# A change to a kernel

A Trainium2 kernel in raw Bass. Each change is traced through the code before it is run; then its result is given, and at the end why.

## The inputs

From the reference program:

~~~python
D_MODEL = 1024
BATCH = 1
SEQ = 1024
DEPTH = 1
HEAD = 64
RMS_EPS = 1e-6
A_WIDTH = D_MODEL
A_HEADS = A_WIDTH // HEAD
DECAY_LORA = 64
ICL_LORA = 64
GATE_LORA = 128
VRES_LORA = 32
A_COLS = 3 * A_WIDTH + DECAY_LORA + ICL_LORA + GATE_LORA
A_SPLITS = (A_WIDTH, 2 * A_WIDTH, 3 * A_WIDTH, 3 * A_WIDTH + DECAY_LORA, 3 * A_WIDTH + DECAY_LORA + ICL_LORA)
GN_EPS = 64e-5
DILATION_GROUPS = ((128, 1), (512, 4), (2048, 16))
B_HEADS_PER_GROUP = 4
B_HEADS = B_HEADS_PER_GROUP * len(DILATION_GROUPS)
B_WIDTH = B_HEADS * HEAD
B_OUT = B_HEADS_PER_GROUP * HEAD
B_COLS = 3 * B_WIDTH
DIL_BLOCK = 128
ROPE_THETA = 10000.0
C_WIDTH = D_MODEL
C_GROUPS = 8
C_CHUNK = 128
C_COLS = 2 * C_WIDTH
LN_EPS = 1e-5
N_BRANCHES = 3
GATE_COLS = N_BRANCHES * D_MODEL
IN_COLS = A_COLS + B_COLS + C_COLS + GATE_COLS
IN_SPLITS = (A_COLS, A_COLS + B_COLS, A_COLS + B_COLS + C_COLS)
N_GROUPS = 4
EXPERTS_PER_GROUP = 8
N_EXPERTS = N_GROUPS * EXPERTS_PER_GROUP
TOP_K = 2
~~~

The reference program's inputs, by name, type and shape:

~~~text
x: float32 [1, 1024, 1024]
norm_mix: float32 [1, 1024]
w_in: float32 [1, 1024, 10752]
mu_a: float32 [1, 3328]
w_decay0: float32 [1, 1024]
w_decay2: float32 [1, 64, 1024]
a0: float32 [1, 1024]
a2: float32 [1, 64, 1024]
g2: float32 [1, 128, 1024]
k_k: float32 [1, 1024]
k_a: float32 [1, 1024]
r_k: float32 [1, 16, 64]
lnx_w: float32 [1, 1024]
lnx_b: float32 [1, 1024]
vres_mu: float32 [0, 32]
vres_w1: float32 [0, 1024, 32]
vres_w2: float32 [0, 32, 1024]
vres_b: float32 [0, 1024]
sgu_ln_w: float32 [1, 1024]
sgu_ln_b: float32 [1, 1024]
sgu_ws: float32 [1, 8, 128, 128]
sgu_bs: float32 [1, 8, 128]
gate_b: float32 [1, 3, 1024]
w_pa: float32 [1, 1024, 1024]
w_pb: float32 [1, 256, 1024]
w_pc: float32 [1, 1024, 1024]
w_out: float32 [1, 1024, 1024]
norm_ffn: float32 [1, 1024]
router_grp: float32 [1, 1024, 4]
router_grp_b: float32 [1, 4]
router_exp: float32 [1, 1024, 32]
router_exp_b: float32 [1, 32]
moe_w1: float32 [1, 32, 1024, 512]
moe_w3: float32 [1, 32, 1024, 512]
moe_w2: float32 [1, 32, 512, 1024]
norm_final: float32 [1024]
~~~

## The kernel

This version passes the check below. Parts that the changes do not touch are left out, as marked.

~~~python
from contextlib import ExitStack
import concourse.bass as bass
from concourse import mybir
import numpy as np
F32 = mybir.dt.float32
I32 = mybir.dt.int32
U32 = mybir.dt.uint32
U8 = mybir.dt.uint8
ALU = mybir.AluOpType
ACT = mybir.ActivationFunctionType
AX = mybir.AxisListType
ds = bass.ds
P = 128
T = 1024
D = 1024
KT = D // P
NT = T // P
HALF = 512
HEAD = 64
A_WIDTH = D
PAIRS = A_WIDTH // P
CH = 64
# ... lines 23 to 32 left out
WIDE_UNITS = (*range(LEAD_UNITS), LAST_WINDOW, SIDE_UNITS - 1)
# ... lines 34 to 54 left out
N_EXPERTS = N_GROUPS * PER_GROUP
FF = D // 2
# ... lines 57 to 67 left out
RING = 10
# ... lines 69 to 72 left out
PE_TILES = (0, 2, 4, 6)
# ... lines 74 to 95 left out
def level_masks():
    t, s = np.meshgrid(np.arange(P), np.arange(P), indexing="ij")
# ... lines 98 to 102 left out
    return np.stack(masks).astype(np.float32)
LEVELS = 6
def constants():
    c = {}
    p = np.arange(P)
    row, col = np.meshgrid(p, p, indexing="ij")
    same = row // CH == col // CH
# ... lines 110 to 115 stand in the diff
    c["fold"] = (row % CH == col)[:, :CH]
    c["eye_block"] = np.tile(np.eye(GRID).reshape(1, -1), (P, 1))
    running = np.tile((np.arange(T) % CH != 0)[None], (P, 1))
    inv = (np.float32(10000.0) ** (-np.arange(0, HEAD, 2, dtype=np.float32) / np.float32(HEAD))).astype(np.float32)
    ang = (np.arange(T, dtype=np.float32)[None] * inv[:, None]).astype(np.float32)
    cos, sin = np.cos(ang), np.sin(ang)
    c["rope_cos"] = np.concatenate([cos] * 4)
    c["rope_sin"] = np.concatenate([-sin, sin, -sin, sin])
    prev = np.where(col >= row, 0, NEG)
    own = np.where(col <= row, 0, NEG)
    c["mask_two"] = np.concatenate([prev, own], 1)
    c["mask_pair"] = np.where((col <= row) & (row % 2 == col % 2), 0, NEG)
    c["before"] = row < col
    c["thresholds"] = np.tile((np.arange(8) * SLOTS)[None], (P, 1))
    c["block_start"] = np.tile((np.arange(UNITS + MAX_EXTRA + 1) * SLOTS)[None], (P, 1))
    c["slot_back"] = np.tile((np.arange(P) - SLOTS)[None], (P, 1))
    e = np.arange(N_EXPERTS)
    c["rank_key"] = np.tile((np.maximum(STATIC - e, 0) * 4 * T * N_EXPERTS - e)[None], (P, 1))
    c["rank_col"] = c["rank_key"][0][p % N_EXPERTS][:, None]
    c["expert_ids"] = np.tile(np.arange(N_EXPERTS)[None], (P, 1))
    c["extra_ids"] = np.tile(np.arange(MAX_EXTRA)[None], (P, 1))
    c["token_ids"] = p[:, None] + P * np.arange(NT)[None]
    c["causal"] = row <= col
    return {k: np.ascontiguousarray(v, dtype=np.float32) for k, v in c.items()} | {"running": running.astype(np.uint8)}
# ... lines 140 to 148 left out
    def after(self, name, i=0):
# ... lines 150 to 153 left out
    def sb(self, name, shape, dt=F32):
        return self.ctx.enter_context(self.nc.sbuf_tensor(f"{self.tag}_{name}", shape, dt))
# ... lines 156 to 166 left out
def norm_block(nc, k, x, table_rows, ident_d, hT, table, ident, xt, diag, junk, stat, warm, blank, rows, pp, next_loads, next_clears, next_products):
# ... lines 168 to 175 left out
    mean, rstd, scaled, moved = (k.sem(f"norm_{n}") for n in ("mean", "rstd", "scaled", "hT"))
    turned = k.sem("norm_turned")
    prow = pp[:, 4, 0:N_ROWS]
    def bank2(b):
        return pp[:, b:b + 2, :].rearrange("p a n -> p (a n)")
    with nc.Block() as block:
# ... lines 182 to 213 left out
        def _(dve):
# ... lines 215 to 219 left out
            def scale(t):
                dve.wait_ge(squares, t + 1)
                dve.tensor_scalar(stat[:, t, 1:2], stat[:, t, 0:1], 1.0 / D, RMS_EPS, ALU.mult, ALU.add).then_inc(mean, 1)
# ... lines 223 to 229 left out
                dve.tensor_scalar(diag[t % 2], ident[:, :], stat[:, t, 2:3], None, ALU.mult).then_inc(scaled, 1)
# ... lines 231 to 240 left out
        def _(pe):
# ... lines 242 to 247 left out
            for t in range(NT):
# ... lines 249 to 251 left out
                for kt in range(KT):
                    mm = pe.matmul(bank2(2 * (t % 2))[:, kt * P:(kt + 1) * P], xt[t][:, kt * P:(kt + 1) * P], diag[t % 2],
# ... lines 254 to 260 left out
def phase_rwkv(nc, x, table_rows, w_in, w_decay2, a2, g2, cd, hT, table, ident, ya_d, z_channel, z_token, blocks_g, blocks_t, blocks_n, w0, spare_w, w0_in):
    marks = []
    with ExitStack() as ctx:
        k = Kit(nc, "rwkv", ctx, marks)
        J = NCH // 2
        NG = 2
        GJ = J // NG
        M = 2 * J
        GM = M // NG
        one_bd = spare_w[:, 0, :]
# ... lines 271 to 276 stand in the diff
        lom = k.sb("lom", [P, 2])
        wt_kv = k.sb("wt_kv", [P, KT, P])
        wt = (w0, wt_kv[:, :, :], wt_kv[:, :, :])
        lw = k.sb("lw", [P, 3, P])
        omp = k.sb("omp", [P, 8 * N_PAIR])
        RA = k.sb("RA", [P, 3, T])
        kx, v, icl, pw, pinv, kk, sq, Y, y_out = (
            k.sb(n, [P, T]) for n in ("k", "v", "icl", "pw", "pinv", "kk", "sq", "Y", "y_out"))
        sig, Bh, Kh, cs = pinv, kk, sq, pw
        bonus = [k.sb(f"bonus{u}", [P, T]) for u in range(2)]
        plast = [k.sb(f"plast{u}", [P, NCH]) for u in range(2)]
        TT = k.sb("TT", [P, M, 7, CH])
        G = k.sb("G", [P, M, 2, CH])
        Tt = k.sb("Tt", [P, M, CH])
        Nt = k.sb("Nt", [P, M, CH])
        Xf = k.sb("Xf", [P, GM, CH])
        ET = k.sb("ET", [P, 2, GJ, CH])
        RH = k.sb("RH", [P, 2, GJ, CH])
        LY = k.sb("LY", [P, 2, 2, GJ, CH])
        Sf = k.sb("Sf", [P, 2, CH])
# ... lines 297 to 299 left out
        prod = Xf[:, :, :].rearrange("p m n -> p (m n)")[:, 0:GRID * GRID]
        HK = KT // 2
        TS = k.sb("TS", [P, 4, HK, HALF])
        T1, T2, T3, T4 = (TS[:, i, :, :] for i in range(4))
        side_raw = k.sb("side_raw", [P, KT, 2 * P])
        side_sum = k.sb("side_sum", [P, 3, HK, P])
        side_z = {n: k.sb(f"side_z{n}", [P, HALF]) for n in ("x", "e1", "e2")}
        scr = LY[:, :, :, :, :].rearrange("p c y j n -> p (c y j n)")
        pp = k.ps("pp", [P, 8, HALF])
        const_in = k.sem("const_in")
        lora_w_in = k.sem("lora_w_in")
        cleared = k.sem("cleared")
        lora_mm = k.sem("lora_mm")
# ... lines 313 to 325 left out
        diag_in = k.sem("diag_in")
        inv_out = k.sem("inv_out")
        inv_in = k.sem("inv_in")
# ... lines 329 to 338 stand in the diff
            return table[:, first + a * 8 + p:first + a * 8 + p + 1]
        def rest(a, p):
            return omp[:, a * 8 + p:a * 8 + p + 1]
        def chunked(ap):
            return ap.rearrange("p (c t) -> p c t", t=CH)
        def bank2(b):
            return pp[:, b:b + 2, :].rearrange("p a n -> p (a n)")
# ... lines 346 to 349 left out
        def over(ap, n):
            return ap.unsqueeze(1).to_broadcast([P, n, CH])
        def r_of(p):
            return RA[:, 2 * (p % 2), :]
        at = RA[:, 1, :]
        rn = at
# ... lines 356 to 388 left out
        def turn_bank(j):
            return 7 if j % 2 else 4
# ... lines 391 to 394 left out
        def lora(sp, j, p):
            src = (w_decay2, a2, g2)[j]
            rows = (slice(0, 64), slice(64, 128), slice(0, 128))[j]
            sp.dma_start(lw[rows, j, :], src[:, p * P:(p + 1) * P]).then_inc(lw_in[j], 16)
        def side_weights(sp, u):
# ... lines 400 to 406 stand in the diff
                sp.dma_start(dst, src).then_inc(const_in, 16)
            projection(sp, 1, 0)
            sp.wait_ge(cleared, 1)
# ... lines 410 to 426 left out
        flat = TT[:, :, :, :].rearrange("p m a n -> p (m a n)")
        xt = [flat[:, t * D:(t + 1) * D] for t in range(NT - 1)]
        spare = G[:, :, :, :].rearrange("p m a n -> p (m a n)")
        norm_block(nc, k, x, table_rows, cd["ident"], hT, table, ident, xt + [spare[:, 0:D]], [Y[:, u * P:(u + 1) * P] for u in range(2)], y_out[:, :],
# ... lines 431 to 433 left out
        def _(sp):
# ... lines 435 to 442 left out
            for p in range(PAIRS):
# ... lines 444 to 470 left out
                for src, dst in ((blocks_t, Tt), (blocks_n, Nt)):
                    for b in range(2 * BLOCKS):
                        rows, cols = b * GRID, b % BLOCKS * GRID
                        sp.dma_start(dst[rows:rows + GRID, :, cols:cols + GRID],
                                     src[b * M:(b + 1) * M, :, :].rearrange("m s t -> s m t")).then_inc(inv_in, 16)
                if p + 1 == PAIRS:
                    next_side(LAST_WINDOW + 1)
                if p >= 1:
                    sp.wait_ge(PM["g"], 2 * p)
                    lora(sp, 2, p)
                    sp.wait_ge(PV["Yg"], 2 * p)
# ... lines 482 to 485 left out
            sp.wait_ge(PV["Yg"], 2 * PAIRS)
# ... lines 487 to 492 left out
        def _(pe):
# ... lines 494 to 496 left out
                                   start=kt == 0, stop=kt == KT - 1)
                return mm
            def across(bank, lhsT, rhs, h):
# ... lines 500 to 506 stand in the diff
                return {"M1": (corner(u, 0, 0), B11), "M2": (corner(u, 0, 1), B21), "M3": (s4, B22), "M4": (corner(u, 1, 1), T4),
                        "M5": (s1, T1), "M6": (s2, T2), "M7": (s3, T3)}[name]
            def ready(u, name):
                wide = u in WIDE_UNITS
                if name == side_order(u)[0]:
# ... lines 512 to 514 left out
                    elif u:
# ... lines 516 to 563 left out
                    next(sides)
            def gap(p, g, i):
                if i or g or p + 1 == PAIRS:
# ... lines 567 to 576 stand in the diff
                pe.wait_ge(lw_in[0], 16 * p + 16)
                for h in range(2):
                    pe.wait_ge(PA["k"], 4 * p + 2 * h + 2)
                    across(5 + h, lw[:, 0, :], lo[:, 0, :], h).then_inc(PM["w"], 1)
            def lora_a(p):
                pe.wait_ge(lw_in[1], 16 * p + 16)
                for h in range(2):
                    pe.wait_ge(PA["sig"], 2 * p + h + 1)
                    across(5 + h, lw[:, 1, :], lo[:, 0, :], h).then_inc(PM["a"], 1)
            def project_r(p):
                pe.wait_ge(wt_in[0], 16 * p + 16)
                pe.wait_ge(PA["icl"], 2 * p + 2)
                if p >= 2:
                    pe.wait_ge(PV["Yv"], p - 1)
                for h in range(2):
                    project(5 + h, wt[0], h).then_inc(PM["r"], 1)
            def sum_kk(p):
                pe.wait_ge(PA["sq"], p + 1)
                for h in range(2):
                    pe.wait_ge(PA["r"], 4 * p + 2 * h + 2)
                    across(5 + h, one_bd, sq, h).then_inc(PM["kk"], 1)
# ... lines 598 to 602 left out
            def sum_rk(p):
                pe.wait_ge(PV["rk2"], p + 1)
                for h in range(2):
                    pe.wait_ge(PA["v"], 4 * p + 2 * h + 2)
                    across(5 + h, one_bd, rn, h).then_inc(PM["rk"], 1)
            def lora_g(p, banks=(5, 6)):
                pe.wait_ge(lw_in[2], 16 * p + 16)
                for h in range(2):
                    if p + 2 < PAIRS:
                        pe.wait_ge(PV["bonus"], 2 * p + h + 5)
# ... lines 613 to 630 stand in the diff
                lo_i = 0 if p % 2 == 0 else 1
                for name, n in (("rt", p + 1), ("at", 2 * p + 2), ("bt", p + 1), ("kt", p + 1)):
                    pe.wait_ge(PV[name], n)
                if 4 * p + jj >= 2:
                    pe.wait_ge(PV["UP"], 2 * (4 * p + jj - 1))
                    pe.wait_ge(PV["G"], 4 * p + jj - 1)
                if jj == 0 and p:
                    pe.wait_ge(PV["Y"], 2 * p)
                if jj == 1:
                    pe.wait_ge(side_dve, summed(LEAD_UNITS + 2 * p - 1, "C12"))
                for j in (2 * jj, 2 * jj + 1):
                    for b, x in enumerate((icl, kx)):
                        for h, c2 in ((0, 0), (1, 1), (0, 1), (1, 0)):
                            rows, tok = slice(h * CH, (h + 1) * CH), slice((2 * j + c2) * CH, (2 * j + c2 + 1) * CH)
                            col = (j % 2) * 256 + b * P
                            out = pp[c2 * CH:(c2 + 1) * CH, 2 * (jj % 2) + h, col:col + P]
                            mm = pe.matmul(out.rearrange("p (a t) -> p a t", a=2), x[rows, tok], RA[rows, lo_i:lo_i + 2, tok],
                                           start=True, stop=True)
                mm.then_inc(PM["gram"], 1)
            def turn(p, j):
                if j == 0:
                    pe.wait_ge(PV["Kh"], p + 1)
                    pe.wait_ge(PV["Bh"], p + 1)
                    pe.wait_ge(PV["vadd"], p + 1)
                    if p:
                        pe.wait_ge(PV["Sf"], NCH * p)
                if p + j == 0:
                    pe.wait_ge(side_dve, summed(LEAD_UNITS - 1, "C22"))
                if j == 1 and p:
                    pe.wait_ge(side_dve, summed(LEAD_UNITS + 2 * p - 1, "C12"))
                elif j == 1:
# ... lines 662 to 668 stand in the diff
                for c2 in range(2):
                    rows = slice(c2 * CH, (c2 + 1) * CH)
                    mm = pe.matmul(bank[rows, m, 0:n], lhsT[rows], rhs[rows], start=True, stop=True)
                return mm
            def z0(p, g):
                pe.wait_ge(PV["G"], 4 * p + 4)
                pe.wait_ge(PA["TT"], 8 * p + 8)
                if g:
                    pe.wait_ge(PA["Z0"], 2 * p + 1)
                else:
                    pe.wait_ge(PV["UP"], 8 * p + 8)
                for m in range(GM):
                    mm = by_half(units(3), m, G[:, g * GM + m, 1, :], TT[:, g * GM + m, 3, :])
                mm.then_inc(PM["Z0"], 1)
            def chunks(p, g):
# ... lines 684 to 688 left out
                else:
                    pe.wait_ge(PV["Sf"], 8 * n)
                for m in ms:
                    mm = by_half(units(0), m % GM, G[:, m, 0, :], Tt[:, m, :])
                mm.then_inc(PM["X4"], 1)
# ... lines 694 to 696 left out
                pe.wait_ge(PV["Xf"], 2 * n + 1)
                if n:
                    pe.wait_ge(PV["Y"], n)
                    pe.wait_ge(PA["LY"], n)
                for m in ms:
                    mm = by_half(units(1), m % GM, Nt[:, m, :], Xf[:, m % GM, :])
                mm.then_inc(PM["T4"], 1)
# ... lines 704 to 707 left out
                mm.then_inc(PM["N4"], 1)
                gap(p, g, 1)
                pe.wait_ge(PV["T4"], n + 1)
                for m in ms:
                    mm = by_half(units(0), m % GM, G[:, m, 0, :], Tt[:, m, :])
                mm.then_inc(PM["X5"], 1)
# ... lines 714 to 716 left out
                pe.wait_ge(PV["Xf"], 2 * n + 2)
                pe.wait_ge(PV["N4"], n + 1)
                for m in ms:
                    mm = by_half(units(2), m % GM, Xf[:, m % GM, :], Nt[:, m, :])
                mm.then_inc(PM["N5"], 1)
                gap(p, g, 3)
                pe.wait_ge(PV["N5"], n + 1)
                pe.wait_ge(PA["Z0"], 2 * p + 2)
                if n:
                    pe.wait_ge(PV["Sf"], 8 * n)
# ... lines 727 to 729 left out
                mm.then_inc(PM["UT"], 1)
# ... lines 731 to 738 left out
                mm.then_inc(PM["ER"], 1)
# ... lines 740 to 752 left out
                mm.then_inc(PM["LY"], 1)
                gap(p, g, 5)
                pe.wait_ge(PV["RH"], n + 1)
                pe.wait_ge(PA["LY"], n + 1)
                if g == 0:
                    pe.wait_ge(PV["S0"], p + 1)
                for i in range(2 * GJ):
                    c = 8 * g + i
                    j, c2 = i // 2, i % 2
                    if i or g:
                        pe.wait_ge(PV["Sf"], NCH * p + c)
                    for h in range(2):
                        rows = slice(h * CH, (h + 1) * CH)
                        mm = pe.matmul(pp[rows, 4 if c2 == 0 else 0, 0:CH], ET[rows, c2, j, :], Sf[rows, c % 2, :], start=True, stop=True)
                    mm.then_inc(PM["S"], 1)
                    for h in range(2):
                        rows = slice(h * CH, (h + 1) * CH)
                        mm = pe.matmul(pp[rows, 1, c2 * 256 + j * CH:c2 * 256 + (j + 1) * CH], Sf[rows, c % 2, :], RH[rows, c2, j, :],
                                       start=True, stop=True)
                    if i + 1 == 2 * GJ:
                        mm.then_inc(PM["Y"], 1)
# ... lines 774 to 782 left out
            side(16)
            sum_rk(0)
            side(4 * SIDE_STEPS * LEAD_UNITS - 16)
            for p in range(PAIRS):
# ... lines 787 to 794 stand in the diff
                    side(14)
                if p + 1 < PAIRS:
                    project_k(p + 1)
                    z0(p, 0)
# ... lines 799 to 809 left out
                else:
                    z0(p, 0)
                    sum_var(p - 1)
                    side(14)
# ... lines 814 to 820 stand in the diff
            side(4 * SIDE_STEPS - 4)
        @block.scalar
        def _(act):
            act.wait_ge(lora_dve, 1)
# ... lines 825 to 832 left out
            def shifted(name, dst, col, p):
                if p >= 2:
                    act.wait_ge(PV["Y"], 2 * p - 2)
                for h in range(2):
                    act.wait_ge(PM[name], 2 * p + h + 1)
                    act.activation(half(dst, h), pp[:, 5 + h, :], ACT.Copy, scale=rest(col, p)).then_inc(PA[name], 1)
# ... lines 839 to 841 left out
            def gates(p):
# ... lines 843 to 848 left out
                if p:
                    act.wait_ge(PM["gram"], 4 * p)
# ... lines 851 to 853 left out
            def squares(p):
                if p:
                    act.wait_ge(PM["turn"], 8 * p)
# ... lines 857 to 864 left out
                act.wait_ge(PV["kmax"], 2 * p + 2)
                act.activation(sq[:, :], sq[:, :], ACT.Sqrt).then_inc(PA["root"], 1)
            def yroot(p):
# ... lines 868 to 874 stand in the diff
            def side_copy(u, name, dst, stored):
                act.wait_ge(side_mm, side_product(u, name) + 1)
                if stored:
                    act.wait_ge(side_stored[dst], 16 * stored)
                act.activation(side_z[dst][:, :], pp[:, side_bank(u, name), :], ACT.Copy).then_inc(side_copied, 1)
            def side_store(u, src, tile, h):
                col, row = side_place(u)
                if row is None:
                    at_col = u // SIDE_KINDS * 2 * P + tile * P
                    dst = z_token[h * HALF:(h + 1) * HALF, at_col:at_col + P].rearrange("(t p) n -> p t n", p=P)
                    act.dma_start(dst, side_z[src][:, :].rearrange("p (t n) -> p t n", t=4)).then_inc(side_stored[src], 16)
                else:
                    act.dma_start(z_channel[row + tile * P:row + (tile + 1) * P, h * HALF:(h + 1) * HALF],
                                  side_z[src][:, :]).then_inc(side_stored[src], 16)
# ... lines 889 to 970 left out
            for p in range(PAIRS):
# ... lines 972 to 978 left out
                if p + 1 < PAIRS:
# ... lines 980 to 987 left out
                    if p:
                        act.wait_ge(PV["RH"], 2 * p)
# ... lines 990 to 995 left out
                    act.wait_ge(PM["turn"], 8 * p + 8)
                    act.wait_ge(PV["bonus"], 2 * p + 2)
# ... lines 998 to 1015 left out
        def _(pool):
            for p in range(PAIRS):
                if p:
                    pool.wait_ge(PM["UT"], 2 * p)
                    pool.wait_ge(PV["N5"], 2 * p)
# ... lines 1021 to 1023 left out
        def _(dve):
# ... lines 1025 to 1032 left out
            dve.tensor_tensor(T4, B21, T2, ALU.subtract).then_inc(tsums, 1)
            for j in range(2):
                dve.wait_ge(lora_act, j + 3)
                for h in range(2):
                    n = HALF - h
                    toks = slice(h * HALF + 1, h * HALF + 1 + n)
# ... lines 1039 to 1045 stand in the diff
                done[0] += 1
                assert summed(u, name) == done[0], (u, name)
                ins.then_inc(side_dve, 1)
# ... lines 1049 to 1065 left out
            def side_add(u, name):
                dst, product, after = {"C11": ("x", "M1" if u not in WIDE_UNITS else "M2", "x"), "F": ("e1", "M5", "e1"),
# ... lines 1068 to 1074 left out
            def add_shift(name, mark, dst, p):
                dve.wait_ge(PA[name], 4 * p + 4)
                dve.tensor_tensor(dst[:, 1:T], dst[:, 1:T], scr[:, 1:T], ALU.add).then_inc(PV[mark], 1)
            def keys(p):
                add_shift("k", "kadd", kx, p)
                dve.wait_ge(PV["kadd"], p + 1)
                if p:
                    dve.wait_ge(PM["turn"], 8 * p)
                dve.tensor_scalar(kk[:, :], kx[:, :], column(K_K, p), None, ALU.mult).then_inc(PV["kk"], 1)
                dve.wait_ge(PA["sig"], 2 * p + 2)
                if p:
# ... lines 1086 to 1088 left out
                    dve.wait_ge(PV["at"], 2 * p)
                dve.tensor_tensor_scan(cs[:, :], running[:, :], sig[:, :], 0.0, ALU.mult, ALU.add).then_inc(PV["cs"], 1)
                dve.wait_ge(PA["icl"], 2 * p + 2)
                if p:
                    dve.wait_ge(PM["rk"], 2 * p)
# ... lines 1094 to 1099 left out
            def norms(p):
                for h in range(2):
                    dve.wait_ge(PM["kk"], 2 * p + h + 1)
# ... lines 1103 to 1111 left out
            def scaled(p):
# ... lines 1113 to 1117 left out
                    dve.tensor_tensor(half(bonus[p % 2], h), pp[:, 5 + h, :], half(v, h), ALU.mult).then_inc(PV["bonus"], 1)
# ... lines 1119 to 1127 left out
                dve.tensor_copy(plast[p % 2][:, :].unsqueeze(2), chunked(pw[:, :])[:, :, CH - 1:CH]).then_inc(PV["pl"], 1)
                dve.wait_ge(PV["kt"], p + 1)
                dve.wait_ge(PV["kn"], p + 1)
                dve.tensor_tensor(chunked(Kh[:, :]), chunked(kx[:, :]), last, ALU.mult).then_inc(PV["Kh"], 1)
# ... lines 1132 to 1134 left out
                dve.scalar_tensor_tensor(out=chunked(at)[:, :, 1:CH], in0=chunked(kk[:, :])[:, :, 1:CH], scalar=-1.0,
                                         in1=chunked(pw[:, :])[:, :, 0:CH - 1], op0=ALU.mult,
                                         op1=ALU.mult).then_inc(PV["at"], 1)
                dve.tensor_scalar(chunked(at)[:, :, 0:1], chunked(kk[:, :])[:, :, 0:1], -1.0, None,
                                  ALU.mult).then_inc(PV["at"], 1)
                yield
                dve.tensor_tensor(icl[:, :], kk[:, :], icl[:, :], ALU.mult).then_inc(PV["b"], 1)
# ... lines 1142 to 1146 left out
                dve.wait_ge(PV["at"], 2 * p + 2)
                dve.tensor_tensor(chunked(Bh[:, :]), chunked(icl[:, :]), last, ALU.mult).then_inc(PV["Bh"], 1)
            def masks(p, jj):
                n = 4 * p + jj
                dve.wait_ge(PM["gram"], n + 1)
                if jj == 0 and p:
                    dve.wait_ge(PM["N5"], 2 * p)
                    dve.wait_ge(PM["X5"], 2 * p)
                    dve.wait_ge(PM["Z0"], 2 * p)
                    dve.wait_ge(PM["LY"], 2 * p)
                    dve.wait_ge(diag_out, 16 * 2 * BLOCKS * p)
                b0 = 2 * (jj % 2)
                both = pp[:, b0:b0 + 2, :].rearrange("p a n -> p (a n)").rearrange("p (m b a t) -> p a m b t", m=4, b=2, a=2)
                r_i = p % 2
                ms = slice(4 * jj, 4 * jj + 4)
                strict8 = strict.unsqueeze(1).unsqueeze(1).to_broadcast([P, 4, 2, CH])
                upto8 = upto.unsqueeze(1).to_broadcast([P, 4, CH])
                dve.tensor_tensor(G[:, ms, :, :], both[:, 1 - r_i, :, :, :], strict8, ALU.mult).then_inc(PV["G"], 1)
                for b in range(2):
                    dve.tensor_tensor(TT[:, ms, 5 + b, :], both[:, r_i, :, b, :], upto8, ALU.mult).then_inc(PV["UP"], 1)
            def invert(p):
# ... lines 1168 to 1171 left out
                for i in range(1, GRID):
                    left = tb[:, 0:i, 0:i].rearrange("p s q -> p q s")
                    right = gb[:, 0:i, i:i + 1].rearrange("p s o -> p o s").to_broadcast([P, i, i])
# ... lines 1175 to 1177 left out
                    dve.tensor_tensor(out, left, right, ALU.mult).then_inc(PV["step"], 1)
                    dve.wait_ge(PV["step"], n + 1)
                    dve.tensor_reduce(tb[:, i, 0:i], out, AX.X, ALU.add).then_inc(PV["step"], 1)
# ... lines 1181 to 1190 stand in the diff
            def inverse_deviation(p):
                dve.wait_ge(PA["yroot"], p + 1)
                dve.reciprocal(y_out[:, :], y_out[:, :]).then_inc(PV["Yp"], 1)
            def finish(p):
                dve.wait_ge(PV["Yp"], p + 1)
                dve.tensor_tensor(Y[:, :], Y[:, :], y_out[:, :], ALU.mult).then_inc(PV["Yn"], 1)
                dve.wait_ge(PV["Yn"], p + 1)
                dve.tensor_scalar(Y[:, :], Y[:, :], column(LNX_W, p), column(LNX_B, p), ALU.mult, ALU.add).then_inc(PV["Yl"], 1)
            def gated(p):
                dve.wait_ge(PV["Yl"], p + 1)
                dve.tensor_tensor(Y[:, :], Y[:, :], bonus[p % 2][:, :], ALU.add).then_inc(PV["Yb"], 1)
                yield
                dve.wait_ge(PV["Yb"], p + 1)
                for h in range(2):
                    dve.wait_ge(PM["g"], 2 * p + h + 1)
                    dve.tensor_tensor(half(y_out, h), half(Y, h), pp[:, 5 + h if p + 1 < PAIRS else 3 * h, :], ALU.mult).then_inc(PV["Yg"], 1)
# ... lines 1207 to 1220 left out
            def chunks(p, g, other):
# ... lines 1222 to 1227 left out
                dve.wait_ge(PM["X4"], n + 1)
                if n:
                    dve.wait_ge(PM["N5"], n)
                dve.tensor_tensor(Xf[:, :, :], units(0), over(lfold[:, 0, :], GM), ALU.mult).then_inc(PV["Xf"], 1)
# ... lines 1232 to 1234 left out
                dve.wait_ge(PM["T4"], n + 1)
                dve.tensor_tensor(Tt[:, ms, :], Tt[:, ms, :], units(1), ALU.add).then_inc(PV["T4"], 1)
                dve.wait_ge(PM["N4"], n + 1)
                dve.tensor_tensor(Nt[:, ms, :], Nt[:, ms, :], units(2), ALU.add).then_inc(PV["N4"], 1)
                between(1)
                side_add(u, "C11")
                dve.wait_ge(PM["X5"], n + 1)
                dve.tensor_tensor(Xf[:, :, :], units(0), over(lfold[:, 1, :], GM), ALU.mult).then_inc(PV["Xf"], 1)
                between(1)
                dve.wait_ge(PM["N5"], n + 1)
                dve.wait_ge(PV["N4"], n + 1)
                dve.tensor_tensor(Nt[:, ms, :], Nt[:, ms, :], units(2), ALU.add).then_inc(PV["N5"], 1)
                if n:
                    dve.wait_ge(PM["S"], 8 * n)
                    dve.wait_ge(PM["Y"], n)
                ends = plast[p % 2][:, 8 * g:8 * g + 8].rearrange("p (j c) -> p c j", c=2).unsqueeze(3).to_broadcast([P, 2, GJ, CH])
                dve.wait_ge(PV["pl"], p + 1)
                dve.tensor_tensor(ET[:, :, :, :], fold.unsqueeze(1).unsqueeze(1).to_broadcast([P, 2, GJ, CH]), ends,
                                  ALU.mult).then_inc(PV["diag"], 1)
                between(3)
                dve.wait_ge(PM["ER"], n + 1)
                dve.wait_ge(PV["diag"], n + 1)
                both = pp[:, 0:2, :].rearrange("p c (j a n) -> p c j a n", j=GJ, a=2)
                dve.tensor_tensor(ET[:, :, :, :], ET[:, :, :, :], both[:, :, :, 0, :], ALU.add).then_inc(PV["E"], 1)
                toks = r_of(p)[:, g * HALF:(g + 1) * HALF].rearrange("p (j c t) -> p c j t", j=GJ, c=2)
                dve.tensor_tensor(RH[:, :, :, :], both[:, :, :, 1, :], toks, ALU.add).then_inc(PV["RH"], 1)
                if g == 0:
                    dve.memset(Sf[:, 0, :], 0.0).then_inc(PV["S0"], 1)
                dve.wait_ge(PA["LY"], n + 1)
                for i in range(2 * GJ):
                    c = 8 * g + i
                    j, c2 = i // 2, i % 2
                    dve.wait_ge(PM["S"], NCH * p + c + 1)
                    dve.tensor_tensor(Sf[:, (c + 1) % 2, :], pp[:, 4 if c2 == 0 else 0, 0:CH], LY[:, c2, 0, j, :],
                                      ALU.add).then_inc(PV["Sf"], 1)
                    if i in (1, 3):
                        side_add(u, "F" if i == 1 else "C22")
                dve.wait_ge(PM["Y"], n + 1)
                if g == 0 and p:
                    dve.wait_ge(PV["Yb"], p)
                    dve.wait_ge(PV["Yg"], 2 * p)
                out = Y[:, g * HALF:(g + 1) * HALF].rearrange("p (j c t) -> p c j t", j=GJ, c=2)
                dve.tensor_tensor(out, pp[:, 1, :].rearrange("p (c j t) -> p c j t", c=2, j=GJ), LY[:, :, 1, :, :],
                                  ALU.add).then_inc(PV["Y"], 1)
# ... lines 1279 to 1297 left out
                pass
            for name in ("C11", "F", "C22", "C12"):
                side_add(1, name)
# ... lines 1301 to 1308 stand in the diff
                if p + 1 < PAIRS:
                    keys(p + 1)
                    if p:
                        variance(p - 1)
                    invert(p)
                    receive(p + 1)
# ... lines 1315 to 1325 left out
                    side_add(LAST_WINDOW, "C22")
                    side_add(LAST_WINDOW, "C12")
                other = beside(p)
                for g in range(NG):
# ... lines 1330 to 1336 stand in the diff
            inverse_deviation(PAIRS - 1)
            finish(PAIRS - 1)
            side_add(SIDE_UNITS - 1, "F")
# ... lines 1340 to 1348 left out
def phase_qkv(nc, w_in, w_pc, w0, w0_in, z_u, z_v, ws, bs, ln_w, ln_b, cd, hT, ident, QK, VS, yC, y_extra, rows):
    with ExitStack() as ctx:
# ... lines 1351 to 1354 left out
        HK = KT // 2
# ... lines 1356 to 1365 left out
        pp = k.ps("pp", [P, 8, HALF])
        w_s = [k.sem(f"w_s{u}") for u in range(4)]
        wv_s = [k.sem(f"wv_s{g}") for g in range(3)]
        const_in = k.sem("const_in")
# ... lines 1370 to 1374 left out
        sums = k.sem("sums")
# ... lines 1376 to 1388 left out
        V = {n: k.sem(f"dve_{n}") for n in ("sin", "cos", "rot", "stats", "mean", "eps", "rstd", "norm", "w", "b", "bias", "out")}
# ... lines 1390 to 1394 left out
        T1, T2, T3, T4 = (yC[:, 2 * i:2 * i + 2, :].rearrange("p a n -> p (a n)").rearrange("p (k n) -> p k n", k=HK) for i in range(4))
        tiles = [w[:, 0, :, :], w[:, 1, :, :]] + [wv[:, :, :].rearrange("p k n -> p (k n)")[:, u * KT * P:(u + 1) * KT * P]
                                                  .rearrange("p (k n) -> p k n", k=KT) for u in range(2)]
        def bank2(b):
            return pp[:, b:b + 2, :].rearrange("p a n -> p (a n)")
# ... lines 1400 to 1488 left out
            op(dve.tensor_tensor(T4, B21, T2, ALU.subtract), "T4")
# ... lines 1490 to 1578 left out
        def _(pe):
# ... lines 1580 to 1600 left out
            def values(n):
# ... lines 1602 to 1609 left out
                src = wv[:, :, :] if g == 1 else pair_values()
# ... lines 1611 to 1689 left out
    tiles = []
# ... lines 1691 to 1693 left out
def phase_attend(nc, cd, scratch, z_gate, w_pc, ya_d, QK, VS, ident, table, yA, yB, yC, mT, w_pa, w_pb, wp0, wp0_in, w0_in):
    with ExitStack() as ctx:
# ... lines 1696 to 1713 left out
        pp = k.ps("pp", [P, 8, HALF])
        const_in = k.sem("const_in")
# ... lines 1716 to 1723 left out
        S = k.sem("scores")
        PT = k.sem("turned")
        PV = k.sem("weighted")
# ... lines 1727 to 1855 left out
        def _(act):
            def queries(r):
                for u, n, group, j, windows, blk in pair(r):
                    if r:
                        act.wait_ge(S, n - 1)
                    src = moving_tokens(QK[:, group * 2:group * 2 + 2, :], group, j, blk)
# ... lines 1862 to 1889 left out
        def _(dve):
            dve.wait_ge(const_in, 32)
            def channel_gate(n):
                kt, h = n // 2, n % 2
                dst = mT[:, kt, h * HALF:(h + 1) * HALF]
# ... lines 1895 to 1964 left out
def phase_merge(nc, z_gates, w_pa, w_pb, yA, yB, table, mT, w_out, wo, wo_in, wp0, wp0_in, spare):
    with ExitStack() as ctx:
        k = Kit(nc, "merge", ctx)
        Q = KT // 2
        HK = KT // 2
        zg = [k.sb(f"zg{u}", [P, 2, T]) for u in range(2)]
        wp = [wp0] + [k.sb(f"wp{u}", [P, KT + 2, P]) for u in range(1, 4)]
        T1, T2, T3, T4 = (spare[:, i // 2, (i % 2) * HK * HALF:(i % 2 + 1) * HK * HALF].rearrange("p (k n) -> p k n", k=HK) for i in range(4))
# ... lines 1973 to 1975 left out
        pp = k.ps("pp", [P, 8, HALF])
# ... lines 1977 to 1995 left out
        def _(dve):
# ... lines 1997 to 2016 left out
            def gated(x, kt, h, b, name):
# ... lines 2018 to 2020 left out
                dst = mT[:, kt, columns(h)]
                op(dve.tensor_tensor(dst, dst, x, ALU.add), f"add{name}")
                marks[kt, h] = marks[f"add{name}"]
            def gated_bank(bank, kt, h, b, name):
# ... lines 2025 to 2029 left out
                dst = mT[:, kt, columns(h)]
# ... lines 2031 to 2041 left out
            op(dve.tensor_tensor(T4, B21, T2, ALU.subtract), "T4")
# ... lines 2043 to 2081 left out
        def _(sp):
# ... lines 2083 to 2090 left out
            def gates_in(q):
                for u in range(2):
                    if q:
                        sp.wait_ge(V, marks[f"multPB{2 * u + 1}{q - 1}"])
                    src = z_gates[0:2 * D, :].rearrange("(b k p) t -> p b k t", b=2, p=P)[:, :, 2 * q + u, :]
# ... lines 2096 to 2160 left out
def phase_out(nc, x, wr_g, wr_e, rb_g, rb_e, norm_ffn, cd, mT, wo, wo_in, free, ident, x2_d, h2_d, nf,
              slot_u, wts, unit_i, extra_i, tok_u, moe):
    with ExitStack() as ctx:
# ... lines 2164 to 2185 left out
        sums = k.sb("sums", [P, NT, 3])
# ... lines 2187 to 2203 left out
        pp = k.ps("pp", [P, 8, HALF])
# ... lines 2205 to 2227 left out
        def bank2(b):
            return pp[:, b:b + 2, :].rearrange("p a n -> p (a n)")
# ... lines 2230 to 2232 left out
        def _(dve):
# ... lines 2234 to 2263 left out
                dve.tensor_scalar(st[u][:, 1:2], st[u][:, 0:1], 1.0 / D, RMS_EPS, ALU.mult, ALU.add).then_inc(V.mark("mean"), 1)
# ... lines 2265 to 2288 left out
            E = N_EXPERTS
# ... lines 2290 to 2386 left out
        def _(pe):
# ... lines 2388 to 2393 left out
            def turn(t):
# ... lines 2395 to 2454 left out
                act.wait_ge(V.sem, V.after("mean", t))
# ... lines 2456 to 2474 left out
def phase_experts(nc, moe, w_d, h2_d, y_d, x2_d, x2, nf, ident, tok_u, unit_i, extra_i, slot_u, wts, norm_final, out, spare):
    with ExitStack() as ctx:
# ... lines 2477 to 2485 left out
        pp = k.ps("pp", [P, 8, HALF])
# ... lines 2487 to 2499 left out
        M = k.steps("more_pe", ["turn", "w1", "w3", "w2"])
# ... lines 2501 to 2503 left out
        nf_in, spread, summed, added, squares, mean, roots, rstd, scaled, stored = (
# ... lines 2505 to 2510 left out
        diag = [[spare[:, j, i * P:(i + 1) * P] for j in range(2)] for i in range(len(PE_TILES))]
        block = ctx.enter_context(nc.Block())
        def bank2(b):
            return pp[:, b:b + 2, :].rearrange("p a n -> p (a n)")
# ... lines 2515 to 2538 left out
        def _(sp):
            for i, (w, r) in enumerate(loads):
# ... lines 2541 to 2545 left out
                dst = ring[i % RING].rearrange("p (k n) -> p k n", k=KT if w != "w2" else FF // P)
# ... lines 2547 to 2575 left out
                pool.wait_ge(M.sem, M.after("turn", i - 1))
# ... lines 2577 to 2591 left out
        def _(pe):
            def turn(n):
# ... lines 2594 to 2599 left out
            def up(w, bank, done, n):
# ... lines 2601 to 2603 left out
                for kt in range(KT):
                    for h in range(many):
                        at = slice(h * rows, h * rows + rows)
# ... lines 2607 to 2616 left out
            def lower(n):
# ... lines 2618 to 2623 left out
                for c in range(2):
                    for j in range(FF // P):
                        for h in range(many):
                            at = slice(h * rows, h * rows + rows)
# ... lines 2628 to 2771 left out
                dve.wait_ge(M.sem, M.after("turn", i))
# ... lines 2773 to 2803 left out
def program(nc, d, c, out):
    with ExitStack() as ctx:
# ... lines 2806 to 2814 left out
        with ExitStack() as mixers:
# ... lines 2816 to 2821 left out
            with ExitStack() as attention:
                ka = Kit(nc, "att", attention)
                QK = ka.sb("QK", [P, 2 * B_WIDTH // P, T])
# ... lines 2825 to 2830 left out
            with ExitStack() as weights:
# ... lines 2832 to 2844 left out
                def fetch(engine, i):
                    w, rank = expert_loads()[0][i]
                    dst = ring[i].rearrange("p (k n) -> p k n", k=KT if w != "w2" else FF // P)
# ... lines 2848 to 2881 left out
~~~

## The check

Each version is built for the chip and then run in the instruction-level simulator with its race detector on. The run must end, and the outputs must be finite and agree with the reference within bounds. A version can fail by a data race, a semaphore race, a deadlock, NaN or inf, wrong values, a read of memory that it has not written, or a refusal by the build. The simulator fills memory that was never written with NaN and refuses most reads of bytes that still belong to an earlier tile.

## Change 1, to the kernel above

~~~diff
--- before.py
+++ after.py
@@ -110,6 +110,7 @@
     c["ident"] = np.eye(P)
     c["ones"] = np.ones((P, P))
     c["ones_bd"] = same
+    c["centre"] = (p[:, None] % CH == np.arange(CH)[None]) - 1.0 / HEAD
     c["below"] = p[:, None] % CH < np.arange(CH + 1)[None]
     lm = level_masks()
     c["level_fold"] = (lm[:, :, :CH] + lm[:, :, CH:]).transpose(1, 0, 2).reshape(P, -1)
@@ -271,6 +272,7 @@
         below = k.sb("below", [P, CH + 1])
         strict, upto = below[:, 0:CH], below[:, 1:CH + 1]
         fold = spare_w[:, 1, 0:CH]
+        centre = spare_w[:, 1, CH:P]
         lfold = k.sb("lfold", [P, 2, CH])
         running = k.sb("running", [P, T], U8)
         lo = k.sb("lo", [P, 2, T])
@@ -329,10 +331,10 @@
         blank = k.sem("blank")
         def sems(tag, names):
             return {n: k.sem(f"{tag}_{n}") for n in names.split()}
-        PM = sems("pe", "k w a r v kk rk g mean var gram turn Z0 X4 T4 N4 X5 N5 UT ER LY S Y")
+        PM = sems("pe", "k w a r v kk rk g var gram turn Z0 X4 T4 N4 X5 N5 UT ER LY S Y")
         PA = sems("act", "k r v sig icl sq P Pinv root yroot yq TT Z0 U LY")
         PV = sems("dve", "kadd kk cs ka kf radd rk2 vadd kmax rp kn kt pl Kh rt at b bt Bh bonus G UP step nb "
-                         "Xf T4 N4 N5 diag E RH S0 Sf Y Yc Yv Yp Yn Yl Yb Yg")
+                         "Xf T4 N4 N5 diag E RH S0 Sf Y Yv Yp Yn Yl Yb Yg")
         mu = ROWS["mu_a"][0]
         first = ROWS["w_decay0"][0]
         def column(a, p):
@@ -400,7 +402,7 @@
             sp.dma_start(raw_of(u), weight_columns(w_in, side_place(u)[0], 2 * P)).then_inc(side_w_in[u == 1], 16)
         def first_loads(sp):
             sp.dma_start(side_raw[:, :, :], weight_columns(w_in, 3 * A_WIDTH, 2 * P)).then_inc(lora_w_in, 16)
-            for dst, src in ((one_bd, cd["ones_bd"]), (below[:, :], cd["below"]), (fold, cd["fold"]),
+            for dst, src in ((one_bd, cd["ones_bd"]), (below[:, :], cd["below"]), (fold, cd["fold"]), (centre, cd["centre"]),
                              (lfold[:, :, :].rearrange("p l n -> p (l n)"), cd["level_fold"][:, 4 * CH:6 * CH]),
                              (tb[:, :, :].rearrange("p a b -> p (a b)"), cd["eye_block"]),
                              (running[:, :], cd["running"])):
@@ -500,7 +502,7 @@
                 return pe.matmul(pp[:, bank, :], lhsT, half(rhs, h), start=True, stop=True)
             for j in range(2):
                 lora_down(pe, j, 1, range(KT))
-            pe.wait_ge(const_in, 6 * 16)
+            pe.wait_ge(const_in, 7 * 16)
             B11, B21, B22 = hT[:, 0:HK, 0:HALF], hT[:, HK:KT, 0:HALF], hT[:, HK:KT, HALF:T]
             def factors(u, name):
                 s1, s2, s3, s4 = sums_of(u)
@@ -567,10 +569,10 @@
                     side(4)
             def project_k(p):
                 pe.wait_ge(wt_in[1], 16 * p + 16)
-                if p == 1:
-                    pe.wait_ge(PV["bonus"], 2)
-                if p >= 2:
-                    pe.wait_ge(PV["Yc"], p - 1)
+                if p in (1, 2):
+                    pe.wait_ge(PV["bonus"], 2 * p)
+                if p >= 3:
+                    pe.wait_ge(PV["Yg"], 2 * p - 4)
                 for h in range(2):
                     project(5 + h, wt[1], h).then_inc(PM["k"], 1)
             def lora_w(p):
@@ -613,18 +615,12 @@
                     elif p + 1 < PAIRS:
                         pe.wait_ge(PV["Yv"], p + 1)
                     across(banks[h], lw[:, 2, :], lo[:, 1, :], h).then_inc(PM["g"], 1)
-            def sum_mean(p):
-                pe.wait_ge(PV["Y"], 2 * p + 2)
-                for h in range(2):
-                    if p:
-                        pe.wait_ge(PV["Yg"], 2 * p - 1 + h)
-                    elif h == 0:
-                        pe.wait_ge(PV["bonus"], 4)
-                    across(5 + h, one_bd, Y, h).then_inc(PM["mean"], 1)
             def sum_var(p):
                 pe.wait_ge(PA["yq"], p + 1)
                 if p + 2 < PAIRS:
                     pe.wait_ge(PA["icl"], 2 * (p + 2) + 2)
+                else:
+                    pe.wait_ge(PV["Yg"], 2 * p)
                 for h in range(2):
                     across(5 + h, one_bd, y_out, h).then_inc(PM["var"], 1)
             def grams(p, jj):
@@ -662,7 +658,11 @@
                     pe.wait_ge(side_copied, copied(LEAD_UNITS - 1, "C21"))
                 if j >= 2:
                     pe.wait_ge(PA["TT"], 8 * p + j - 1)
-                for a, x in enumerate((at, Kh, v, Bh)):
+                for h, c2 in ((0, 0), (1, 1), (0, 1), (1, 0)):
+                    rows, toks = slice(h * CH, (h + 1) * CH), slice((2 * j + c2) * CH, (2 * j + c2 + 1) * CH)
+                    pe.matmul(pp[c2 * CH:(c2 + 1) * CH, turn_bank(j), 2 * P + h * CH:2 * P + (h + 1) * CH], v[rows, toks], centre[rows],
+                              start=True, stop=True)
+                for a, x in ((0, at), (1, Kh), (3, Bh)):
                     mm = pe.transpose(pp[:, turn_bank(j), a * P:(a + 1) * P], x[:, j * P:(j + 1) * P], ident[:, :])
                 mm.then_inc(PM["turn"], 1)
             def by_half(bank, m, lhsT, rhs, n=CH):
@@ -787,8 +787,6 @@
                 for jj in range(4):
                     grams(p, jj)
                     turn(p, 2 * jj)
-                    if jj == 1 and p:
-                        sum_mean(p - 1)
                     turn(p, 2 * jj + 1)
                 if p + 1 == PAIRS:
                     pe.wait_ge(PA["TT"], 8 * p + 8)
@@ -814,7 +812,7 @@
                     z0(p, 1)
                 for g in range(NG):
                     chunks(p, g)
-            sum_mean(PAIRS - 1)
+            pe.wait_ge(PV["Y"], 2 * PAIRS)
             lora_g(PAIRS - 1, (0, 3))
             side(4)
             sum_var(PAIRS - 1)
@@ -868,7 +866,7 @@
                 act.wait_ge(PV["Yv"], p + 1)
                 act.activation(y_out[:, :], y_out[:, :], ACT.Sqrt).then_inc(PA["yroot"], 1)
             def ysquare(p):
-                act.wait_ge(PV["Yc"], p + 1)
+                act.wait_ge(PV["Y"], 2 * p + 2)
                 if p:
                     act.wait_ge(y_stored, 16 * p)
                 act.activation(y_out[:, :], Y[:, :], ACT.Square).then_inc(PA["yq"], 1)
@@ -1039,7 +1037,7 @@
                     dve.scalar_tensor_tensor(out=lo[:, j, toks], in0=pp[:, LORA_BANK[h][j], 0:n],
                                              scalar=table[:, mu + 24 + j:mu + 25 + j], in1=lo[:, j, toks],
                                              op0=ALU.mult, op1=ALU.add).then_inc(lora_dve, 1)
-            dve.wait_ge(const_in, 6 * 16)
+            dve.wait_ge(const_in, 7 * 16)
             dve.wait_ge(omp_set, 1)
             done = [0]
             def side_step(ins, u, name):
@@ -1181,10 +1179,6 @@
                     n += 2
                 dve.wait_ge(PV["step"], n)
                 dve.tensor_copy(nb[:, :, :], tb[:, :, :].rearrange("p t s -> p s t")).then_inc(PV["nb"], 1)
-            def centre(p):
-                dve.wait_ge(PM["mean"], 2 * p + 2)
-                dve.scalar_tensor_tensor(out=Y[:, :], in0=bank2(5), scalar=-1.0 / HEAD, in1=Y[:, :], op0=ALU.mult,
-                                         op1=ALU.add).then_inc(PV["Yc"], 1)
             def variance(p):
                 dve.wait_ge(PM["var"], 2 * p + 2)
                 dve.tensor_scalar(y_out[:, :], bank2(5), 1.0 / HEAD, GN_EPS, ALU.mult, ALU.add).then_inc(PV["Yv"], 1)
@@ -1301,8 +1295,6 @@
             for p in range(PAIRS):
                 masks(p, 0)
                 masks(p, 1)
-                if p:
-                    centre(p - 1)
                 masks(p, 2)
                 masks(p, 3)
                 side_sums(LEAD_UNITS + 2 * p)
@@ -1330,7 +1322,6 @@
                     chunks(p, g, other)
                 for _ in other:
                     pass
-            centre(PAIRS - 1)
             side_sums(SIDE_UNITS - 1)
             variance(PAIRS - 1)
             side_add(SIDE_UNITS - 1, "C11")
~~~

### Trace

1. Hunks in order.
- `c["centre"]`: a [128, 64] constant, row p equals e(p % 64) minus 1/64.
- `centre = spare_w[:, 1, CH:P]`: columns 64..127 beside `fold`.
- `PM` loses `mean`; `PV` loses `Yc`.
- `first_loads`: a seventh DMA on `const_in`, into `centre`.
- PE `const_in` wait goes from 96 to 112.
- `project_k`: waits on `PV["bonus"]` for p = 1, 2 and on `PV["Yg"]` for p >= 3; banks 5, 6.
- `sum_mean` removed; `sum_var` gains a `PV["Yg"]` wait.
- `turn`: the transpose of `v` becomes four 64x64 matmuls into `turn_bank(j)`, columns 256..383.
- The `sum_mean` call leaves the loop; the tail call becomes `pe.wait_ge(PV["Y"], 2 * PAIRS)`.
- `ysquare` waits on `PV["Y"]`.
- DVE `const_in` wait becomes 112; `centre(p)` and both its calls removed.

2. Constants. Seven DMAs at 16 each give 112, the count both printed waiters use. The Trainium skill, DMA: Bandwidth & Descriptors, warns that a partial count on a shared semaphore proves nothing; 112 is the full total. PE passes that wait before any `turn`, so `centre` is written before its first read. The slice `spare_w[:, 1, CH:P]` is disjoint from `fold` (0..63) and `one_bd` (index 0). Other users of `spare_w` and further `const_in` waiters would be in omitted lines.

3. Arithmetic. The matmul gives out[t, n] = sum over k of v[k, t] * centre[k, n] = v[n, t] minus the mean over the head's 64 channels. Partition is c2*64 + t, column 256 + h*64 + n. The old transpose put token c2*64 + t on the partition and channel h*64 + n at column 256 + h*64 + n: the layout is identical. Y is linear in v along the value channel provided every path starts from the turned v and `Sf` starts at zero (`dve.memset(Sf[:, 0, :], 0.0)`); the `UT`, `ER`, `LY` products are omitted. `bonus` reads SBUF `v`, still uncentred, as needed. Each matmul has `start=True, stop=True`, so nothing accumulates.

4. Banks 5 and 6 in PE order for pair p, among others: `project_k(p + 1)`, then `lora_w`, `lora_a`, `sum_var(p - 1)`, later `lora_g(p - 1)`. Does `project_k` still wait for the last reader?
- p = 1: `bonus >= 2`, unchanged.
- p = 2 (issued in trip 1): the last writer in trip 0 is `sum_rk(1)`, read by `scaled(1)`, which brings `bonus` to 4; the wait is 2*2 = 4.
- p = 3 (trip 2): `lora_g(0)` in trip 1, read by `gated(0)`, `Yg` = 2; the wait is 2*3 - 4 = 2.
- p = 7: `Yg >= 10`, the end of `gated(4)`, banks written in trip 5.
These equal the removed `sum_mean(p - 2)` waits (`bonus` 4, `Yg` 2p - 4), which PE met earlier in the same trip, so they can be met.

5. `sum_var`, else branch, p + 2 >= 8. p = 6: `Yg >= 12`, `gated(5)` has finished with banks 5, 6; the old `sum_mean(6)` asked the same. p = 7: `Yg >= 14`, as `sum_mean(7)` did; `gated(6)` follows `finish(6)`, so `variance(6)` has read `bank2(5)` by then. `gated(7)` would bring 16 and is not required, so no cycle forms.

6. Tail. `lora_g(7, (0, 3))` overwrites bank 0, read by the DVE `Sf` steps. `PV["Y"] >= 16` comes from the DVE write of `Y` in `chunks(7, 1)`, behind waits on `PM["S"]`, and is the wait `sum_mean(7)` carried. Its `Yg` waits 13, 14 moved to `sum_var(7)`; DVE already waited for `Yg >= 14` in `chunks(7, 0)` before Y reached 15.

7. `ysquare(p)` reads `Y` after `PV["Y"] >= 2p + 2`, both halves written. It writes `y_out` after `y_stored`, which follows `Yg`. The next writer of `Y` is `finish(p)`, behind `Yp`, `yroot`, `Yv`, `var`, `yq`: ordered after the square. The removed `centre` wait `PM["mean"]` guarded only banks 5, 6 and `Y`. `ysquare` can now be met earlier, never later.

8. The four new matmuls, j = 0, bank 4; the same holds for j = 1 and j = 7 in bank 7.
- (h 0, c2 0): rows 0..63, out partitions 0..63, columns 256..319.
- (1, 1): rows 64..127, out partitions 64..127, columns 320..383.
- (0, 1): rows 0..63, out partitions 64..127, columns 256..319.
- (1, 0): rows 64..127, out partitions 0..63, columns 320..383.
Operands are SBUF fp32, outputs PSUM fp32, both inputs start on the same partition: legal. No semaphore stands between the four.

9. Do different row tiles meet in one bank and quadrant? Matmuls 1 and 4 use row tiles 0 and 64 and both write partitions 0..63 of the same bank. Matmuls 2 and 3 use row tiles 64 and 0, both write partitions 64..127 of the same bank, and are adjacent in the queue. The Trainium skill, PSUM — Partial Sum Buffer, states that different row tiles cannot access one bank at the same time, that software has to synchronise them, and that such writes to one bank and quadrant raised the collision error at four or more columns; here each writes 64, and disjoint columns do not help. The Trainium skill, TensorE: Matmul & The Clock Gate, states that matmuls start and end in program order but that different row groups run concurrently, so order alone does not separate them. The existing code avoids the case: `grams` uses the same (h, c2) order with bank `2 * (jj % 2) + h`, one bank per row tile, and `by_half` ties rows to output partitions. The new loop has `turn_bank(j)` for both h. No line closes this: it is an unsynchronised PSUM bank conflict, first at `turn(0, 0)`.

10. Neighbours. The `PM["turn"]` increment sits on the last transpose, and matmuls complete in program order, so readers of the bank and later writers of `v` remain covered. The waits `PV["vadd"]` and `PA["TT"] >= 8p + j - 1` precede the new matmuls. The following transposes are full-array and write other columns; `start` clears bits, not data.

11. Weighing. Counts, layout and the relocated waits close in steps 2 to 7. The fault of step 9 does not depend on cross-engine timing: it lies in consecutive PE instructions and occurs in every `turn`, earliest in pair 0. The forecast is a failure by PSUM bank conflict, classed as a data race, between the matmuls (1, 1) and (0, 1) into bank 4.

Verdict before the run: it fails with a data race (chance of passing: 22 in 100).

### Result

The version failed with a data race.

~~~text
PsumBankConflict: PSUM bank conflict (core 0): PE WRITE(rwkv_pp) and the earlier PE WRITE(rwkv_pp) both use PSUM bank 4, partitions 64-95, and nothing orders them: the earlier instruction is PE instruction #315 and engine PE is only synchronized with PE instructions through #289. PSUM collision: two Tensor Engine matmuls from different row tiles (stationary operands at SBUF partitions 64 and 0, tiling mode 64x64) write the same PSUM bank quadrant (partitions 64-127 and 64-127) without ordering. The PE array runs different row tiles of one tiling mode concurrently; on trn2 this is NRT error 1004 (PSUM_COLLISION) at 4 or more fp32 columns per matmul and silently wrong sums at 1-2 columns.
Prior Instruction I-1013 :  PE Matmult out=[dt.float32@rwkv_pp_set+264512:[[4096, 64], [1, 64]]] in=[dt.float32@mix_wp0_set+83136:[[1280, 64], [1, 64]], dt.float32@rwkv_v_set+65600:[[1024, 64], [1, 64]]] start_tensor_calc=True stop_tensor_calc=True tile_size=(64, 64) tile_position=(64, 64) 
Current Instruction I-1014 :  PE Matmult out=[dt.float32@rwkv_pp_set+264448:[[4096, 64], [1, 64]]] in=[dt.float32@mix_wp0_set+1216:[[1280, 64], [1, 64]], dt.float32@rwkv_v_set+64:[[1024, 64], [1, 64]]] start_tensor_calc=True stop_tensor_calc=True tile_size=(64, 64) tile_position=(0, 64) 
~~~

## Trying a fix

Step 9 of the trace found this fault. I-1013 (#315) is its matmul (1, 1), from partition 64, and I-1014 its matmul (0, 1), from partition 0; both write partitions 64-127 of bank 4. The row tiles need a completion wait between them.

~~~diff
--- before.py
+++ after.py
@@ -332,5 +332,5 @@
         def sems(tag, names):
             return {n: k.sem(f"{tag}_{n}") for n in names.split()}
-        PM = sems("pe", "k w a r v kk rk g var gram turn Z0 X4 T4 N4 X5 N5 UT ER LY S Y")
+        PM = sems("pe", "k w a r v kk rk g var gram vt turn Z0 X4 T4 N4 X5 N5 UT ER LY S Y")
         PA = sems("act", "k r v sig icl sq P Pinv root yroot yq TT Z0 U LY")
         PV = sems("dve", "kadd kk cs ka kf radd rk2 vadd kmax rp kn kt pl Kh rt at b bt Bh bonus G UP step nb "
@@ -659,8 +659,13 @@
                 if j >= 2:
                     pe.wait_ge(PA["TT"], 8 * p + j - 1)
-                for h, c2 in ((0, 0), (1, 1), (0, 1), (1, 0)):
-                    rows, toks = slice(h * CH, (h + 1) * CH), slice((2 * j + c2) * CH, (2 * j + c2 + 1) * CH)
-                    pe.matmul(pp[c2 * CH:(c2 + 1) * CH, turn_bank(j), 2 * P + h * CH:2 * P + (h + 1) * CH], v[rows, toks], centre[rows],
-                              start=True, stop=True)
+                for h in range(2):
+                    if h:
+                        pe.wait_ge(PM["vt"], 8 * p + j + 1)
+                    for c2 in range(2):
+                        rows, toks = slice(h * CH, (h + 1) * CH), slice((2 * j + c2) * CH, (2 * j + c2 + 1) * CH)
+                        mm = pe.matmul(pp[c2 * CH:(c2 + 1) * CH, turn_bank(j), 2 * P + h * CH:2 * P + (h + 1) * CH], v[rows, toks], centre[rows],
+                                       start=True, stop=True)
+                    if h == 0:
+                        mm.then_inc(PM["vt"], 1)
                 for a, x in ((0, at), (1, Kh), (3, Bh)):
                     mm = pe.transpose(pp[:, turn_bank(j), a * P:(a + 1) * P], x[:, j * P:(j + 1) * P], ident[:, :])
~~~

Both products of row tile 0 finish before row tile 64 starts, in every turn and both banks. Turns run in order, eight a pair, so the count 8p + j + 1 is exact. The new semaphore takes the place of a removed one. The following transposes use the whole array, which should not count as another tile of the same mode. What remains is a fault in the moved waits or omitted readers of the turned v, hidden by the early stop. Chance of passing: 79 in 100.

The patched version passed the check.

The run confirms the wait in `turn` and finds no second fault in the moved waits; the patched version was not run on a chip. The patch cures the fault and keeps the centring in the matmuls. The `vt` wait also holds back the three transposes, which do not need it. One bank per row tile, as in `grams`, is another remedy.

## Why change 1 failed

Different row tiles of one tiling mode run concurrently, so two writes from them into one bank and quadrant need a wait or an explicit drain between them. The rule is that of the PSUM page cited in step 9, and queue order does not supply the wait. Before the change `turn` sent only full-array transposes to its bank, so `turn` never brought two row tiles of one tiling mode into one quadrant. At 64 fp32 columns per matmul, a chip would give error 1004 (not run).

The trace in hindsight. Step 9 decided it, on the tile table of step 8. The other colliding pair of step 9, (0, 0) and (1, 0), was open to the same fault, and the wait in the patched version orders it too. Steps 3, 4 and 7 rested partly on left-out lines: the `UT`, `ER`, `LY` products, the PE order on banks 5 and 6, and `y_stored` following `Yg`. Step 6 examined bank 0 of `lora_g` but not bank 3. The patched version leaves the waits of steps 4 to 7 and the arithmetic of step 3 as the change had them, and it passed, which agrees with those steps.

To carry over. When a full-array transpose or matmul is replaced by matmuls on 64-row or 32-row tiles, list the row tile, bank and output partitions of each. Two different row tiles of one tiling mode writing the same bank and quadrant need separate banks, or a wait or an explicit drain between them, even in disjoint columns.
